# A change to a kernel

A Trainium2 kernel in Tile for eight cores. Each change is traced through the code before it is run; then its result is given, and at the end why.

## The inputs

From the reference program:

~~~python
D_MODEL = 2048
BATCH = 1
SEQ = 512
DEPTH = 1
D_MIX = D_MODEL
M_WIDTH = D_MIX // 2
M_HEADS = 4
M_HEAD_V = M_WIDTH // M_HEADS
M_HEAD_QK = M_HEAD_V // 2
M_CONV = 4
M_CHUNK = 64
S5_CH = D_MIX - M_WIDTH
S5_GROUP_CH = 16
S5_GROUPS = S5_CH // S5_GROUP_CH
S5_STATE = 64
D_FF = 5504
F_CONV = 3
EPS = 1e-6
C_XM = M_WIDTH
C_V = M_WIDTH
C_O = M_WIDTH
C_I = M_HEADS
C_F = M_HEADS
C_U = S5_CH
IN_COLS = C_XM + C_V + C_O + C_I + C_F + C_U
SPLITS = (C_XM, C_XM + C_V, C_XM + C_V + C_O, C_XM + C_V + C_O + C_I, C_XM + C_V + C_O + C_I + C_F)
kernel_name = "hybrid_mlstm_s5_convffn"
f32 = jnp.float32
_first_inputs = setup_float32
_narrow_inputs = setup_float32
~~~

The reference program's inputs, by name, type and shape, before any split over the cores:

~~~text
x: bfloat16 [1, 512, 2048]
norm_mix_g: bfloat16 [1, 2048]
w_in: bfloat16 [1, 2048, 4104]
m_conv_w: bfloat16 [1, 4, 1024]
m_conv_b: bfloat16 [1, 1024]
w_q: bfloat16 [1, 4, 256, 128]
w_k: bfloat16 [1, 4, 256, 128]
m_i_bias: bfloat16 [1, 4]
m_f_bias: bfloat16 [1, 4]
m_head_g: bfloat16 [1, 1024]
m_skip: bfloat16 [1, 1024]
s5_a_re: bfloat16 [1, 64, 64]
s5_a_im: bfloat16 [1, 64, 64]
s5_log_dt: bfloat16 [1, 64]
s5_b_re: bfloat16 [1, 64, 64, 16]
s5_b_im: bfloat16 [1, 64, 64, 16]
s5_c_re: bfloat16 [1, 64, 16, 64]
s5_c_im: bfloat16 [1, 64, 16, 64]
s5_d: bfloat16 [1, 1024]
s5_w_glu: bfloat16 [1, 1024, 1024]
s5_b_glu: bfloat16 [1, 1024]
w_out: bfloat16 [1, 2048, 2048]
norm_ffn_g: bfloat16 [1, 2048]
w_gate: bfloat16 [1, 2048, 5504]
w_val: bfloat16 [1, 2048, 5504]
f_conv_w: bfloat16 [1, 3, 5504]
f_conv_b: bfloat16 [1, 5504]
w_down: bfloat16 [1, 5504, 2048]
norm_final_g: bfloat16 [2048]
~~~

## The kernel

This version passes the check below. Parts that the changes do not touch are left out, as marked.

~~~python
import math
import concourse.bass as bass
from concourse import mybir
G8 = [list(range(8))]
AF = mybir.ActivationFunctionType
OP = mybir.AluOpType
BF = mybir.dt.bfloat16
F32 = mybir.dt.float32
I32 = mybir.dt.int32
EIGHT = ("core_a", "core_b", "hbm")
HEAD = ("core_a", "core_b")
NH = 2
TH = 256
KC = 8
NCH = TH // KC
FJ = 5
# ... lines 17 to 47 left out
def kernel(tc, ins, outs):
    nc = tc.nc
    out = outs[0]
    V, S, PL, PE, SY = nc.vector, nc.scalar, nc.gpsimd, nc.tensor, nc.sync
# ... lines 52 to 55 left out
    es = ExitStack()
    with es:
# ... lines 58 to 63 left out
        def T(shape, dt, name, tag=None):
            return cp.tile(shape, dt, name=name, tag=tag or name)
        def W(shape, dt, name, bufs=1):
            return wk.tile(shape, dt, name=name, bufs=bufs)
        def L(shape, dt, name, bufs=2):
            return late[0].tile(shape, dt, name=name, bufs=bufs)
        def accum(name="A"):
            return pA.tile([128, 512], F32, name="A")
        def mix(name="M"):
            return pM.tile([128, 512], F32, name="M")
# ... lines 74 to 77 left out
        def gather(dst, src, stream, pat="R p f -> S p R f"):
            with tc.collective(replica_groups=G8, shared_outs=[dst], sems=1, stream=stream) as cc:
                (r,) = cc.sems
                inc = cc.remote_dma_broadcast_einops(dst, src, remote_sem=r, repeat=pat)
                cc.wait_inc(r, inc, acquire=[dst])
        are = T([128, 4], BF, "are")
# ... lines 84 to 89 left out
        SY.dma_start(out=xt_tok[0], in_=xv[0])
        S.dma_start(out=are[:], in_=ins["s5_a_re"][0].rearrange("(q g) p -> (g p) q", g=2))
        SY.dma_start(out=xt_tok[1], in_=xv[1])
        S.dma_start(out=aim[:], in_=ins["s5_a_im"][0].rearrange("(q g) p -> (g p) q", g=2))
        for g in range(2):
            S.dma_start(out=ldt[g * 64:g * 64 + 64, :], in_=dview[g:g + 1, :].partition_broadcast(64))
        NR = 56
        NA = 16
        NB = 27
        prmb = T([NB - NA, 128], BF, "prmb")
        prmc = T([NR - NB, 128], BF, "prmc")
# ... lines 101 to 112 left out
        SY.dma_start(out=prma[0:16, :], in_=ins["norm_mix_g"][0].rearrange("(k p) -> k p", p=128))
        SY.dma_start(out=wu, in_=wiv[:, :, bass.ds(own * 128 + 3080, 128)])
        SY.dma_start(out=bre[:], in_=ins["s5_b_re"][0].rearrange("(q g) p c -> (g p) q c", g=2))
        SY.dma_start(out=bim[:], in_=ins["s5_b_im"][0].rearrange("(q g) p c -> (g p) q c", g=2))
        SY.dma_start(out=cre[:], in_=ins["s5_c_re"][0].rearrange("g c p -> (g c) p"))
        SY.dma_start(out=cim[:], in_=ins["s5_c_im"][0].rearrange("g c p -> (g c) p"))
        SY.dma_start(out=wxm, in_=wiv[:, :, bass.ds(hd2 * 256, 256)])
        wv = T([128, 16, 264], BF, "wv")
        SY.dma_start(out=wv[:, :, 0:256], in_=wiv[:, :, bass.ds(hd2 * 256 + 1024, 256)])
        SY.dma_start(out=wv[:, :, 256:264], in_=wiv[:, :, 3072:3080])
        ifb = T([128, 2], BF, "ifb")
        def late_params():
            def prm(r0, n, src, w=128):
                SY.dma_start(out=prmc[r0 - NB:r0 - NB + n, 0:w], in_=src)
            prm(27, 1, ins["m_head_g"][:, :])
            prm(28, 1, ins["m_skip"][:, :])
            prm(29, 1, ins["s5_b_glu"][:, :])
            prm(30, 2, ins["norm_ffn_g"][0].rearrange("(k p) -> k p", p=128))
            for t in range(3):
                prm(32 + t * 5, 5, ins["f_conv_w"][0, t, 0:640].rearrange("(j p) -> j p", p=128))
            prm(47, 3, ins["f_conv_w"][0][:, 640:688], FR)
            prm(50, 5, ins["f_conv_b"][0, 0:640].rearrange("(j p) -> j p", p=128))
            prm(55, 1, ins["f_conv_b"][:, 640:688], FR)
        SY.dma_start(out=xt_tok[2], in_=xv[2])
        SY.dma_start(out=xt_tok[3], in_=xv[3])
        wqk = T([128, 2, 2, 128], BF, "wqk")
        for i, nm in enumerate(("w_q", "w_k")):
            SY.dma_start(out=wqk[:, i], in_=ins[nm][0, 0].rearrange("(b p) f -> p b f", b=2))
        wo = T([128, 16, 128], BF, "wo")
        SY.dma_start(out=wo[:], in_=wiv[:, :, bass.ds(own * 128 + 2048, 128)])
        wglu = T([128, 8, 128], BF, "wglu")
        SY.dma_start(out=wglu[:], in_=ins["s5_w_glu"][0].rearrange("(k p) f -> p k f", p=128))
        xown = T([128, 4, 256], BF, "xown")
        SY.dma_start(out=xown[:], in_=ins["x"][0].rearrange("(t p) d -> p t d", p=128)[:, :, bass.ds(own * 256, 256)])
        wout = T([128, 16, 256], BF, "wout")
        SY.dma_start(out=wout[:], in_=ins["w_out"][0].rearrange("(k p) f -> p k f", p=128))
        gfr = T([128, 256], BF, "gfr")
        gv = ins["w_gate"][0].rearrange("(k p) f -> p k f", p=128)
        lv = ins["w_val"][0].rearrange("(k p) f -> p k f", p=128)
        dv = ins["w_down"][0].rearrange("(r x) f -> r x f", r=8)
        wg = [T([128, 16, 256], BF, "wga"), None]
        wl = [T([128, 16, 256], BF, "wla"), None]
# ... lines 155 to 157 left out
        def hold(dma, after):
            tc.add_manual_dep(
                dma.ins, after.ins.name,
                mybir.DependencyInfo(mybir.DependencyClass.Sync, mybir.DependencyReason.SCHED_ONLY),
                reason="let the exchange go first")
# ... lines 163 to 173 stand in the diff
            hold(SY.dma_start(out=wc[0][:, :, 0:176], in_=gv[:, :, 512:688]), after)
            hold(SY.dma_start(out=wc[0][:, :, 240:416], in_=lv[:, :, 512:688]), after)
            PL.tensor_copy(wc[0][:, :, 192:240], wc[0][:, :, 368:416])
        def load_down(r0, n, tag, after):
            w = T([128, n, FJ, 256], BF, f"wd{r0}", tag)
            for i in range(n):
                wd[r0 + i] = w[:, i]
                hold(SY.dma_start(out=w[:, i], in_=dv[r0 + i, 0:640].rearrange("(j p) f -> p j f", p=128)), after)
        def load_down_r(after):
            wdr[0] = T([FR, 8, 256], BF, "wdr", "wo")
            hold(SY.dma_start(out=wdr[0][:], in_=dv[:, 640:688].rearrange("r p f -> p r f")), after)
            hold(SY.dma_start(out=gfr[:], in_=ins["norm_final_g"].rearrange("(o f) -> o f", o=1).partition_broadcast(128)), after)
        idb = T([128, 128], BF, "idb")
        PL.memset(idb[:], 1.0)
        PL.affine_select(idb[:], idb[:], pattern=[[-1, 128]], compare_op=OP.is_equal, fill=0.0, base=0, channel_multiplier=1)
        idf = T([128, 128], F32, "idf")
        PL.memset(idf[:], 1.0)
        PL.affine_select(idf[:], idf[:], pattern=[[-1, 128]], compare_op=OP.is_equal, fill=0.0, base=0, channel_multiplier=1)
        triu = T([128, 128], F32, "triu")
        PL.memset(triu[:], 1.0)
        PL.affine_select(triu[:], triu[:], pattern=[[1, 128]], compare_op=OP.is_ge, fill=0.0, base=0, channel_multiplier=-1)
        onf = T([128, 128], F32, "onf")
        V.memset(onf[:], 1.0)
        onb = T([128, 128], BF, "onb")
        V.memset(onb[:], 1.0)
# ... lines 199 to 207 left out
        PL.iota(mi[:, 0:9], pattern=[[1, 9]], base=0, channel_multiplier=0)
        PL.iota(mi[:, 9:74], pattern=[[8, 65]], base=-8, channel_multiplier=0)
        PL.dma_start(out=prmb[0:8, :], in_=ins["m_conv_w"][:, :, :].flatten().rearrange("(r p) -> r p", p=128))
        PL.dma_start(out=prmb[8:10, :], in_=ins["m_conv_b"][0].rearrange("(i p) -> i p", i=2))
        PL.dma_start(out=prmb[10:11, :], in_=ins["s5_d"][:, :])
        for i, nm in enumerate(("m_i_bias", "m_f_bias")):
            PL.dma_start(out=ifb[:, i:i + 1], in_=ins[nm][:, :].partition_broadcast(128))
        PL.memset(prmc[:], 0.0)
        pca = T([128, NA], F32, "pca")
        pcb = T([128, NB - NA], F32, "pcb")
        pcc = T([128, NR - NB], F32, "pcc")
        def params(src, dst):
            n = src.shape[0]
            pp = tps()
            PE.transpose(pp[:, 0:n], src[:], idb[0:n, 0:n])
            V.tensor_copy(dst[:], pp[:, 0:n])
        def cols(i, n, P=128):
            t, o = (pca, 0) if i < NA else (pcb, NA) if i < NB else (pcc, NB)
            return t[0:P, i - o:i - o + n]
        def col(i, P=128):
            return cols(i, 1, P)
        stat = T([128, 4, 2], F32, "stat")
# ... lines 230 to 237 stand in the diff
                    for k in range(4):
                        PE.transpose(pv[:, k, t * 128:t * 128 + 128], xt_tok[2 * h + t][:, (kk * 4 + k) * 128:(kk * 4 + k + 1) * 128], idb[:])
                for k in range(4):
                    d = kk * 4 + k
                    if k % 2:
# ... lines 243 to 253 stand in the diff
                ms = W([128, 1], F32, "ms")
                V.tensor_tensor(ms[:], stat[:, t, 0:1], stat[:, t, 1:2], op=OP.add)
# ... lines 256 to 263 stand in the diff
        CA = T([128, KC, 2, 4, 32], BF, "CA")
        rho0 = T([128, 2, 4, NCH + 1], F32, "rho0")
        trig = T([128, 2, 4, NP], F32, "trig")
        sctx = ExitStack()
        st = sctx.enter_context(tc.sbuf_pool(name="st", bufs=1))
        Es = [st.tile([128, KC, 2, 4, 2, 16], BF, name="E")]
        V.memset(Es[0][:], 0.0)
        V.memset(Kt[:], 0.0)
        CT = st.tile([128, 2, 4, 2, 16], BF, name="CT")
        V.memset(CT[:], 0.0)
        V.memset(CA[:], 0.0)
        def X(shape, dt, name):
            return st.tile(shape, dt, name=name)
        def s5_a():
            dt_ = X([128, 4], F32, "dt_")
            S.activation(dt_[:], ldt[:], AF.Exp)
# ... lines 280 to 292 left out
            prod = T([128, 2, 4, NP], F32, "prod", "mG")
            V.tensor_tensor(prod[:, 1], bc(xt[:].unsqueeze(2), [128, 4, NP]), bc(mf[:].unsqueeze(1), [128, 4, NP]), op=OP.mult)
            V.tensor_scalar(prod[:, 0], prod[:, 1], 0.25, None, op0=OP.add)
            rnd = T([128, 2, 4, NP], F32, "rnd", "sG")
# ... lines 297 to 313 left out
            P = X([128, 2, 4, 9], F32, "P")
# ... lines 315 to 350 left out
        def s5_b(P, F):
            E = Es[0]
            def fj(r):
                return bc(F[:, r].rearrange("p q j -> p j q").unsqueeze(3), [128, KC, 4, 16])
            def bb(b):
                return bc(b[:].unsqueeze(1), [128, KC, 4, 16])
            for eng, ri, (b1, b2), op in ((V, 0, (bre, bim), OP.subtract), (PL, 1, (bim, bre), OP.add)):
                e1 = T([128, KC, 4, 16], F32, f"e1{ri}", f"hx{2 * ri}")
                e2 = T([128, KC, 4, 16], F32, f"e2{ri}", f"hx{2 * ri + 1}")
                eng.tensor_tensor(e1[:], fj(0), bb(b1), op=OP.mult)
                eng.tensor_tensor(e2[:], fj(1), bb(b2), op=OP.mult)
# ... lines 362 to 367 stand in the diff
                for j in range(4):
                    for ri in range(2):
                        PE.transpose(pv[:, j, ri, :], E[:, hh * 4 + j, ri].rearrange("p q g c -> p (q g c)"), idb[:])
                (V.tensor_copy if hh else S.copy)(ET[:, hh * 4:hh * 4 + 4], pv)
        def s5_c(P):
            E = Es[0]
            Cm = X([128, 2, 2, 64], BF, "Cm")
            for ri, c in enumerate((cre, cim)):
                S.copy(Cm[:, ri], bc(c[:].unsqueeze(1), [128, 2, 64]))
            p = tps()
            for ri in range(2):
                PE.transpose(p[:, ri * 128:ri * 128 + 128], Cm[:, ri].rearrange("p g s -> p (g s)"), idb[:])
            pcv = p[:, 0:256].rearrange("p (r q g c) -> p r q g c", r=2, q=4, g=2)
            CTc = X([128, 3, 4, 16], BF, "CTc")
            for g in range(2):
                sl = slice(64 * g, 64 * g + 64)
                V.tensor_copy(CTc[sl, 0:2], pcv[sl, :, :, g, :])
                S.copy(CT[sl, :, :, g, :], CTc[sl, 0:2])
            V.tensor_scalar(CTc[:, 2], CTc[:, 1], -1.0, None, op0=OP.mult)
            CTn = X([128, 4, 2, 16], BF, "CTn")
            S.mul(CTn[:], CT[:, 1], -1.0)
            def pw(r):
                return bc(P[:, r, :, 1:9].rearrange("p q t -> p t q").unsqueeze(3), [128, KC, 4, 16])
            def cc_(r):
                return bc(CTc[:, r].unsqueeze(1), [128, KC, 4, 16])
            CA5 = CA[:].rearrange("p t r q (g c) -> p t r q g c", g=2)
            for eng, ri, (x1, x2) in ((V, 0, (0, 1)), (PL, 1, (2, 0))):
                c1 = T([128, KC, 4, 16], F32, f"c1{ri}", f"hx{2 * ri}")
                c2 = T([128, KC, 4, 16], F32, f"c2{ri}", f"hx{2 * ri + 1}")
                eng.tensor_tensor(c1[:], pw(0), cc_(x1), op=OP.mult)
                eng.tensor_tensor(c2[:], pw(1), cc_(x2), op=OP.mult)
                for g in range(2):
                    sl = slice(64 * g, 64 * g + 64)
                    if ri == 0:
# ... lines 402 to 407 stand in the diff
                    for q in range(4):
                        PE.matmul(
                            pk[32 * q:32 * q + 32, j * 32:j * 32 + 32],
                            E[:, j, ri, q].rearrange("p g c -> p (g c)"),
                            CT[:, 0, q].rearrange("p g c -> p (g c)") if ri == 0 else CTn[:, q].rearrange("p g c -> p (g c)"),
                            start=(ri == 0), stop=(ri == 1), tile_position=(0, 32 * q),
# ... lines 414 to 421 stand in the diff
        gts = [T([128, 2, 2, 4], F32, f"gts{h}") for h in range(NH)]
        tho = [T([128, TH], BF, f"tho{h}") for h in range(NH)]
        last_mm = [None]
        def proj_u(h):
            p = accum()
            for k in range(16):
                last_mm[0] = PE.matmul(p[:, 0:TH], wu[:, k, :], xT[h][:, k, :], start=(k == 0), stop=(k == 15))
            V.tensor_tensor(uP[h][:], p[:, 0:TH].rearrange("p (k s) -> p s k", s=KC), rsr[h][:].rearrange("p (k s) -> p s k", s=KC), op=OP.mult)
        def proj_xm(h):
            p = accum()
            for i in range(2):
# ... lines 433 to 440 stand in the diff
                r = rst[:, 2 * h + t:2 * h + t + 1]
                S.mul(gts[h][:, t].rearrange("p a b -> p (a b)"), p[:, 256:264], r)
                S.mul(vv[h][:, t].rearrange("p a b -> p (a b)"), p[:, 0:256], r)
        def proj_o(h):
            p = accum()
            for k in range(16):
                PE.matmul(p[:, 0:TH], wo[:, k, :], xT[h][:, k, :], start=(k == 0), stop=(k == 15))
            to = W([128, TH], F32, "to")
            V.tensor_tensor(to[:], p[:, 0:TH], rsr[h][:], op=OP.mult)
            S.activation(tho[h][:], to[:], AF.Tanh, scale=0.5)
        zin = T([128, 2, 4, NCH + 1], F32, "zin")
        zs = [T([128, 2, 4, NCH + 1], F32, f"zs{h}") for h in range(NH)]
        yg = [T([128, TH], BF, f"yg{h}") for h in range(NH)]
        yG, mG, sG = [None] * 2, [None] * 2, [None] * 2
        def s5(h):
            t1 = W([128, 2, 4, NCH], F32, "zt1")
            t2 = W([128, 2, 4, NCH], F32, "zt2")
            pvs = [mix() for q in range(4)]
            for ri in range(2):
                for s in range(KC):
                    for q in range(4):
                        sl = slice(32 * q, 32 * q + 32)
                        PE.matmul(pvs[q][:, ri * NCH:ri * NCH + NCH], ET[sl, KC - 1 - s, ri, :], uP[h][sl, s, :],
                                  start=(s == 0), stop=(s == KC - 1), tile_position=(32 * q, 0))
            k0 = 9 + NCH * h
            for q in range(4):
                pq = pvs[q][:, 0:2 * NCH].rearrange("p (r k) -> p r k", r=2)
                for tt, cs in ((t1, 0), (t2, 1)):
                    V.tensor_tensor(tt[:, :, q, :], pq, bc(trig[:, cs, q, k0 + 1:k0 + 1 + NCH].unsqueeze(1), [128, 2, NCH]), op=OP.mult)
            V.tensor_tensor(zin[:, 0, :, 1:], t1[:, 0], t2[:, 1], op=OP.add)
            V.tensor_tensor(zin[:, 1, :, 1:], t1[:, 1], t2[:, 0], op=OP.subtract)
            if h == 0:
                V.memset(zin[:, :, :, 0:1], 0.0)
            else:
                V.tensor_copy(zin[:, :, :, 0:1], zs[h - 1][:, :, :, NCH:NCH + 1])
            V.tensor_tensor_scan(
                zs[h][:].rearrange("p r q k -> p (r q k)"), rho0[:].rearrange("p r q k -> p (r q k)"),
                zin[:].rearrange("p r q k -> p (r q k)"), 0.0, op0=OP.mult, op1=OP.add)
            z = zs[h][:, :, :, 0:NCH]
            for tt, cs in ((t1, 0), (t2, 1)):
                V.tensor_tensor(tt[:], z, bc(trig[:, cs, :, k0:k0 + NCH].unsqueeze(1), [128, 2, 4, NCH]), op=OP.mult)
# ... lines 482 to 487 stand in the diff
                PE.matmul(py[:, j * NCH:TH], Kt[:, j, :], uf[:, 0:(KC - j) * NCH], start=(j == 0), stop=False, skip_group_check=True)
            for t in range(KC):
                for ri in range(2):
                    for q in range(4):
                        PE.matmul(py[32 * q:32 * q + 32, t * NCH:t * NCH + NCH], CA[:, t, ri, q, :], sb[:, ri, q, :],
# ... lines 493 to 501 stand in the diff
                V.tensor_scalar(hb[:], col(29), 0.5, None, op0=OP.mult)
            p = accum()
            for r in range(8):
                PE.matmul(p[:, 0:TH], wglu[:, r, :], yG[h][:, r, :], start=(r == 0), stop=(r == 7))
            tg = W([128, TH], F32, "tg")
            S.activation(tg[:], p[:, 0:TH], AF.Tanh, scale=0.5, bias=hb[:])
# ... lines 508 to 524 stand in the diff
        lf = [T([128, 2], F32, f"lf{h}") for h in range(NH)]
        av = [T([128, 2], F32, f"av{h}") for h in range(NH)]
        ab = [T([128, 2], F32, f"ab{h}") for h in range(NH)]
        Am = [T([128, TH], F32, f"Am{h}") for h in range(NH)]
        LS = math.log(128.0 ** -0.5)
        def mlstm_conv(h):
            p = mix()
            for i in range(2):
                for t in range(4):
                    PE.matmul(p[:, i * TH:i * TH + TH], dgw[:, i, t, :], xms[:, i, h * TH + t:h * TH + t + TH], start=(t == 0), stop=(t == 3))
            th = W([128, 2, TH], F32, "cth")
            sx = W([128, 2, TH], F32, "csx")
            for i in range(2):
# ... lines 538 to 543 stand in the diff
                    PE.matmul(p[:, i * TH:i * TH + TH], wqk[:, i, b, :], cc2[h][:, b, :], start=(b == 0), stop=(b == 1))
            S.copy(qk[h][:].rearrange("p a b -> p (a b)"), p[:])
        def mlstm_gates(h):
            gi = W([128, 2, 2], F32, "gi")
            V.tensor_tensor(gi[:], gts[h][:, :, :, bass.ds(head, 1)].squeeze(3), bc(ifb[:].unsqueeze(1), [128, 2, 2]), op=OP.add)
            ii, ff = gi[:, :, 0], gi[:, :, 1]
            af = W([128, 2], F32, "af")
            V.scalar_tensor_tensor(af[:], ff, -1.0, ff, op0=OP.mult, op1=OP.max)
            tf = W([128, 2], F32, "tf")
            S.activation(tf[:], af[:], AF.Tanh, scale=0.5)
            S.activation(tf[:], tf[:], AF.Ln, scale=0.5, bias=half[:])
            V.scalar_tensor_tensor(lf[h][:], ff, 0.0, tf[:], op0=OP.min, op1=OP.add)
            p = mix()
            prev = [lf[g][:, t:t + 1] for g in range(h + 1) for t in range(2)]
            for t in range(2):
                n = 2 * h + t
                PE.matmul(p[:, t:t + 1], triu[:], lf[h][:, t:t + 1], start=True, stop=(n == 0))
                for m in range(n):
                    PE.matmul(p[:, t:t + 1], onf[:], prev[m], start=False, stop=(m == n - 1))
            bs = W([128, 2], F32, "bs")
# ... lines 564 to 574 stand in the diff
            Em = W([128, TH], F32, "Em")
            V.tensor_tensor(Em[:], p[:, TH:2 * TH], Am[h][:], op=OP.add)
# ... lines 577 to 589 stand in the diff
                ps = mix()
                PE.matmul(ps[:, i0:TH], qk[g][:, 1, t * 128:t * 128 + 128], qk[h][:, 0, i0:TH], start=True, stop=True)
# ... lines 592 to 608 stand in the diff
                    PE.matmul(pq[:, t:t + 1], sq[:, i, t * 128:t * 128 + 128], c256[:], start=(i == 0), stop=(i == 2))
# ... lines 610 to 620 stand in the diff
            V.tensor_scalar(skc[:], cc2[h][:].rearrange("p a b -> p (a b)")[:, bass.ds(par * TH, TH)], gsc[:, 1:2], None, op0=OP.mult)
            t1 = W([128, TH], F32, "mt1")
            V.tensor_tensor(t1[:], pn[:, bass.ds(par * TH, TH)], rr[:], op=OP.mult)
            V.scalar_tensor_tensor(t1[:], t1[:], gsc[:, 0:1], skc[:], op0=OP.mult, op1=OP.add)
            mm = T([128, TH], BF, f"mm{h}")
# ... lines 626 to 631 stand in the diff
        x1k = [None] * 4
        xG = [None] * 2
        stG = [T([128, 8, 2], F32, f"stG{h}") for h in range(NH)]
        rsF = [T([128, TH], BF, f"rsF{h}") for h in range(NH)]
        def resid_setup():
            p = tps()
            pv = p.rearrange("p (c t) -> p c t", c=2)
            for t in range(4):
                for c in range(2):
                    PE.transpose(pv[:, c, t * 128:t * 128 + 128], xown[:, t, c * 128:c * 128 + 128], idb[:])
# ... lines 642 to 653 stand in the diff
            xG[h] = T([128, 8, 2, TH], BF, f"xG{h}", f"xT{h}")
            gather(xG[h][:].rearrange("p r c t -> p r (c t)"), xm_[:].rearrange("p c t -> p (c t)"), "x")
            x1[h] = L([128, 2, TH], F32, "x1", 1)
# ... lines 657 to 662 stand in the diff
                    PE.matmul(ps[:, t:t + 1], sq[:, c, t * 128:t * 128 + 128], onb[:, 0:1], start=(c == 0), stop=(c == 1))
# ... lines 664 to 670 stand in the diff
            V.tensor_scalar(sm[:], sm[:], 1.0 / 2048, 1e-6, op0=OP.mult, op1=OP.add)
            PL.tensor_tensor(sm[:], sm[:], mhalf[:, 0:2], op=OP.pow)
            pr = mix()
            for t in range(2):
                dg = W([128, 128], F32, f"dr{t}")
                V.tensor_scalar(dg[:], idf[:], sm[:, t:t + 1], None, op0=OP.mult)
                PE.matmul(pr[:, t * 128:t * 128 + 128], onf[:], dg[:], start=True, stop=True)
            S.copy(rsF[h][:], pr[:, 0:TH])
        def resid_back(h):
            for t in range(2):
                p = mix()
                for c in range(2):
                    PE.transpose(p[:, c * 128:c * 128 + 128], x1[h][:, c, t * 128:t * 128 + 128], idf[:])
                x1k[2 * h + t] = T([128, 256], F32, f"x1k{2 * h + t}", ("cc0", "cc1", "qk0", "qk1")[2 * h + t])
                S.copy(x1k[2 * h + t][:], p[:, 0:256])
        glb = [None] * (FJ + 1)
        hG = [[None] * (FJ + 1) for h in range(NH)]
        HTAG = (("hx0", "hx1", "hx2", "hx3", "ET", "yG"), ("mG", "hx0", "hx1", "hx2", "hx3", "ET"))
        GTAG = ("zs0", "zs1", "zin", "rho0", "Am0", "Am1")
        def ffn(h, j):
            p = accum()
            P = 128 if j < FJ else FR
            if h == 0:
                glb[j] = T([128, 2 + 512], BF, f"glb{j}", GTAG[j])
                PL.memset(glb[j][:, 0:2], 0.0)
            if j < FJ:
                for n in range(2):
                    for k in range(16):
                        w = (wg, wl)[n][j // 2][:, k, (j % 2) * 128:(j % 2) * 128 + 128] if j < 4 else wc[0][:, k, n * 240:n * 240 + 128]
                        last_mm[0] = PE.matmul(p[:, n * TH:n * TH + TH], w, xG[h][:, k // 2, k % 2, :], start=(k == 0), stop=(k == 15))
                pg, pl = p[:, 0:TH], p[:, TH:2 * TH]
                wi = [col(32 + t * 5 + j) for t in range(3)]
                bi = col(50 + j)
            else:
                for k in range(16):
                    last_mm[0] = PE.matmul(p[0:112, 0:TH], wc[0][:, k, 128:240], xG[h][:, k // 2, k % 2, :], start=(k == 0), stop=(k == 15))
                vs = L([FR, TH], F32, "vs")
                S.copy(vs[:], p[64:112, 0:TH])
                pg, pl = p[0:FR, 0:TH], vs[:]
                wi = [col(47 + t, FR) for t in range(3)]
                bi = col(55, FR)
            return p, pg, pl, wi, bi, P
        def ffn_e(h, j, st):
            p, pg, pl, wi, bi, P = st
            g = glb[j]
            o = h * TH
            V.tensor_tensor(g[0:P, 2 + o:2 + o + TH], pg, rsF[h][0:P, :], op=OP.mult)
            a = L([128, TH], F32, "fa")
            S.activation(a[0:P], g[0:P, 2 + o:2 + o + TH], AF.Identity, scale=wi[2], bias=bi)
            V.scalar_tensor_tensor(a[0:P], g[0:P, 1 + o:1 + o + TH], wi[1], a[0:P], op0=OP.mult, op1=OP.add)
            V.scalar_tensor_tensor(a[0:P], g[0:P, o:o + TH], wi[0], a[0:P], op0=OP.mult, op1=OP.add)
            ge = L([128, TH], BF, "ge")
            S.activation(ge[0:P], a[0:P], AF.Gelu_apprx_tanh)
            V.tensor_tensor(ge[0:P], ge[0:P], rsF[h][0:P, :], op=OP.mult)
            hd = L([128, TH], BF, "hid", 3)
            V.tensor_tensor(hd[0:P], ge[0:P], pl, op=OP.mult)
            hG[h][j] = T([128 if j < FJ else FR, 8, TH], BF, f"hG{h}_{j}", HTAG[h][j])
            gather(hG[h][j][:], hd[0:P], "h")
        def down(t):
            h, tl = t // 2, t % 2
            p = accum()
            n = 0
            for j in range(FJ + 1):
                for r in range(8):
                    rhs = wd[r][:, j, :] if j < FJ else wdr[0][:, r, :]
                    PE.matmul(p[:, 0:256], hG[h][j][:, r, tl * 128:tl * 128 + 128], rhs, start=(n == 0), stop=(n == 8 * FJ + 7))
# ... lines 737 to 741 left out
            S.activation(jk[:], x2[:], AF.Square, accum_out=msg[:, 128:129])
# ... lines 743 to 745 left out
            sm = L([128, 1], F32, "osum")
            V.tensor_reduce(sm[:], oG[:, :, 128:129].rearrange("p r o -> p o r"), axis=mybir.AxisListType.X, op=OP.add)
            V.tensor_scalar(sm[:], sm[:], 1.0 / 2048, 1e-6, op0=OP.mult, op1=OP.add)
            PL.tensor_tensor(sm[:], sm[:], mhalf[:, 0:1], op=OP.pow)
# ... lines 750 to 812 stand in the diff
            ffn_e(1, j, ffn(1, j))
        for t in range(2, 4):
            down(t)
~~~

## The check

Each version is built for the chip and then run in the instruction-level simulator with its race detector on. The run must end, and the outputs must be finite and agree with the reference within bounds. A version can fail by a data race, a semaphore race, a deadlock, NaN or inf, wrong values, a read of memory that it has not written, or a refusal by the build. The simulator fills memory that was never written with NaN and refuses most reads of bytes that still belong to an earlier tile. Tile gives a tile its slot at its first write; tiles of one tag take their slots in the order in which the code first writes them, while other ready work may be reordered; a deadlock over slots is found when the kernel is built. The race detector takes semaphore waits and drains, with what follows from them, as order. Queue order serves between TensorE's matmuls and transposes, except in the row-tile case below; on another engine it does not order a compute instruction's write after an earlier compute instruction's read, whatever the distance. It also counts as data races, when nothing orders them, two engines on one PSUM bank and 32-partition quadrant, reads included; two matmuls from different row tiles of one tiling mode into one bank and quadrant; and two Pool instructions in which different Q7 cores both read or both write the same 16 partitions, the cores being counted from each operand's start partition. A wait on an engine's compute instruction covers its earlier compute instructions. Most reads of SBUF or PSUM bytes last written under another tensor's name are refused, padding included.

## Change 1, to the kernel above

~~~diff
--- before.py
+++ after.py
@@ -163,11 +163,11 @@
         def load_ffn_a():
             SY.dma_start(out=wg[0][:], in_=gv[:, :, 0:256])
             SY.dma_start(out=wl[0][:], in_=lv[:, :, 0:256])
-        def load_ffn_b():
+        def load_ffn_b(a0, a1):
             wg[1] = T([128, 16, 256], BF, "wgb", "xtok0")
             wl[1] = T([128, 16, 256], BF, "wlb", "xtok1")
-            SY.dma_start(out=wg[1][:], in_=gv[:, :, 256:512])
-            SY.dma_start(out=wl[1][:], in_=lv[:, :, 256:512])
+            hold(SY.dma_start(out=wg[1][:], in_=gv[:, :, 256:512]), a0)
+            hold(SY.dma_start(out=wl[1][:], in_=lv[:, :, 256:512]), a1)
         def load_ffn_c(after):
             wc[0] = T([128, 16, 416], BF, "wgc", "wux")
             PL.memset(wc[0][:, :, 176:192], 0.0)
@@ -230,8 +230,8 @@
         rst = T([128, 4], F32, "rst")
         xT = [T([128, 16, TH], BF, f"xT{h}") for h in range(NH)]
         rsr = [T([128, TH], F32, f"rsr{h}") for h in range(NH)]
-        def norm_x(h):
-            for kk in range(4):
+        def norm_x(h, kks=range(4)):
+            for kk in kks:
                 p = pM.tile([128, 1024], BF, name="M")
                 pv = p.rearrange("p (k t) -> p k t", k=4)
                 for t in range(2):
@@ -243,11 +243,11 @@
                         S.activation(xT[h][:, d, :], pv[:, k, :], AF.Identity, scale=col(d))
                     else:
                         V.tensor_scalar(xT[h][:, d, :], pv[:, k, :], col(d), None, op0=OP.mult)
-        def stat_x(h):
-            pr = mix()
+        def stat_v(h):
+            dgs = []
             for t in (2 * h, 2 * h + 1):
                 xx = xt_tok[t]
-                jj = T([128, 2, 1024], BF, f"junk{t}", "yG")
+                jj = T([128, 2, 1024], BF, f"junk{t}", "junk")
                 j1, j2 = jj[:, 0], jj[:, 1]
                 S.activation(j1, xx[:, 0:1024], AF.Square, accum_out=stat[:, t, 0:1])
                 V.scalar_tensor_tensor(j2, xx[:, 1024:2048], 1.0, xx[:, 1024:2048], op0=OP.mult, op1=OP.mult, accum_out=stat[:, t, 1:2])
@@ -256,8 +256,13 @@
                 V.tensor_scalar(ms[:], ms[:], 1.0 / 2048, 1e-6, op0=OP.mult, op1=OP.add)
                 PL.tensor_tensor(rst[:, t:t + 1], ms[:], mhalf[:, 0:1], op=OP.pow)
                 dg = W([128, 128], F32, f"dx{t % 2}")
-                V.tensor_scalar(dg[:], idf[:], rst[:, t:t + 1], None, op0=OP.mult)
-                PE.matmul(pr[:, (t % 2) * 128:(t % 2) * 128 + 128], onf[:], dg[:], start=True, stop=True)
+                PL.tensor_scalar(dg[:], idf[:], rst[:, t:t + 1], None, op0=OP.mult)
+                dgs.append(dg)
+            return dgs
+        def stat_p(h, dgs):
+            pr = mix()
+            for t in range(2):
+                PE.matmul(pr[:, t * 128:t * 128 + 128], onf[:], dgs[t][:], start=True, stop=True)
             S.copy(rsr[h][:], pr[:, 0:TH])
         Kt = T([128, KC, 128], BF, "Kt")
         ET = T([128, KC, 2, 128], BF, "ET")
@@ -362,6 +367,8 @@
                 for g in range(2):
                     sl = slice(64 * g, 64 * g + 64)
                     (V if g else eng).tensor_tensor(E[sl, :, ri, :, g, :], e1[sl], e2[sl], op=op)
+        def s5_bt():
+            E = Es[0]
             for hh in range(2):
                 p = tps()
                 pv = p.rearrange("p (j r s) -> p j r s", j=4, r=2)
@@ -402,6 +409,9 @@
                         V.tensor_tensor(CA5[sl, :, 0, :, g, :], c1[sl], c2[sl], op=OP.subtract)
                     else:
                         (V if g else PL).tensor_tensor(CA5[sl, :, 1, :, g, :], c1[sl], c2[sl], op=OP.subtract)
+            return CTn
+        def s5_k(CTn):
+            E = Es[0]
             pk = mix()
             for j in range(KC):
                 for ri in range(2):
@@ -414,8 +424,11 @@
                         )
             for q in range(4):
                 sl = slice(32 * q, 32 * q + 32)
-                V.tensor_copy(Kt[sl, :, sl], pk[sl, 0:256].rearrange("p (j c) -> p j c", j=KC))
+                (V.tensor_copy if q % 2 else S.copy)(Kt[sl, :, sl], pk[sl, 0:256].rearrange("p (j c) -> p j c", j=KC))
         uP = [T([128, KC, NCH], BF, f"uP{h}") for h in range(NH)]
+        def params_late():
+            params(prmc, pcc)
+            V.tensor_scalar(gsc[:], cols(27, 2), 0.5, None, op0=OP.mult)
         xms = T([128, 2, 3 + 512], BF, "xms")
         V.memset(xms[:, :, 0:3], 0.0)
         vv = [T([128, 2, 2, 128], BF, f"vv{h}") for h in range(NH)]
@@ -433,8 +446,8 @@
                 for k in range(16):
                     PE.matmul(p[:, i * TH:i * TH + TH], wxm[:, k, i * 128:i * 128 + 128], xT[h][:, k, :], start=(k == 0), stop=(k == 15))
             V.tensor_tensor(xms[:, :, 3 + TH * h:3 + TH * h + TH], p[:].rearrange("p (i t) -> p i t", i=2), bc(rsr[h][:].unsqueeze(1), [128, 2, TH]), op=OP.mult)
-        def proj_v(h):
-            for t in range(2):
+        def proj_v(h, ts=range(2)):
+            for t in ts:
                 p = accum()
                 for k in range(16):
                     last_mm[0] = PE.matmul(p[:, 0:264], xT[h][:, k, t * 128:t * 128 + 128], wv[:, k, :], start=(k == 0), stop=(k == 15))
@@ -482,6 +495,8 @@
             sb = W([128, 2, 4, NCH], BF, "sb")
             V.tensor_tensor(sb[:, 0], t1[:, 0], t2[:, 1], op=OP.subtract)
             V.tensor_tensor(sb[:, 1], t1[:, 1], t2[:, 0], op=OP.add)
+            return sb
+        def s5_y(h, sb):
             py = accum()
             uf = uP[h][:].rearrange("p s k -> p (s k)")
             for j in range(KC):
@@ -493,9 +508,10 @@
                                   start=False, stop=(t == KC - 1 and ri == 1), tile_position=(0, 32 * q), skip_group_check=True)
             y2 = W([128, TH], F32, "y2")
             V.scalar_tensor_tensor(y2[:], uf, col(26), py[:, 0:TH], op0=OP.mult, op1=OP.add)
-            S.activation(yg[h][:], y2[:], AF.Gelu_apprx_tanh)
+            yi = S.activation(yg[h][:], y2[:], AF.Gelu_apprx_tanh)
             yG[h] = T([128, 8, TH], BF, f"yG{h}", "yG")
             gather(yG[h][:], yg[h][:], "y")
+            return yi
         hb = T([128, 1], F32, "hb")
         def glu(h):
             if h == 0:
@@ -508,17 +524,18 @@
             yh = W([128, TH], F32, "yh")
             V.tensor_scalar(yh[:], yg[h][:], 0.5, None, op0=OP.mult)
             sm = T([128, TH], BF, f"sm{h}")
-            V.scalar_tensor_tensor(sm[:].rearrange("p (k s) -> p s k", s=KC), tg[:].rearrange("p (s k) -> p s k", s=KC), 1.0,
+            si = V.scalar_tensor_tensor(sm[:].rearrange("p (k s) -> p s k", s=KC), tg[:].rearrange("p (s k) -> p s k", s=KC), 1.0,
                                    yh[:].rearrange("p (s k) -> p s k", s=KC), op0=OP.add, op1=OP.mult)
             sG[h] = T([128, 8, TH], BF, f"sG{h}", "sG")
             gather(sG[h][:], sm[:], "s")
+            return si
         dgw = T([128, 2, 4, 128], BF, "dgw")
         hcb = T([128, 2], F32, "hcb")
         gsc = T([128, 2], F32, "gsc")
         def mlstm_setup():
             for i in range(2):
                 for t in range(4):
-                    V.tensor_scalar(dgw[:, i, t, :], idb[:], col(16 + 2 * t + i), None, op0=OP.mult)
+                    PL.tensor_scalar(dgw[:, i, t, :], idb[:], col(16 + 2 * t + i), None, op0=OP.mult)
             V.tensor_scalar(hcb[:], cols(24, 2), 0.5, None, op0=OP.mult)
         cc2 = [T([128, 2, TH], BF, f"cc{h}") for h in range(NH)]
         qk = [T([128, 2, TH], BF, f"qk{h}") for h in range(NH)]
@@ -538,6 +555,7 @@
                 S.activation(th[:, i], p[:, i * TH:i * TH + TH], AF.Tanh, scale=0.5, bias=hcb[:, i:i + 1])
                 S.activation(sx[:, i], p[:, i * TH:i * TH + TH], AF.Identity, scale=0.5, bias=hcb[:, i:i + 1])
             V.scalar_tensor_tensor(cc2[h][:], th[:], 1.0, sx[:], op0=OP.add, op1=OP.mult)
+        def mlstm_qk(h):
             p = mix()
             for i in range(2):
                 for b in range(2):
@@ -564,11 +582,17 @@
             V.tensor_copy(bs[:], p[:, 0:2])
             V.tensor_tensor(av[h][:], ii, bs[:], op=OP.subtract)
             V.tensor_scalar(ab[h][:], av[h][:], LS, None, op0=OP.add)
-            p = mix()
+            dgs = {}
             for n, src in enumerate((av[h], bs)):
                 for t in range(2):
-                    dg = W([128, 128], F32, f"dg{n}{t}")
-                    V.tensor_scalar(dg[:], idf[:], src[:, t:t + 1], None, op0=OP.mult)
+                    dgs[n, t] = W([128, 128], F32, f"dg{n}{t}")
+                    (V if n else PL).tensor_scalar(dgs[n, t][:], idf[:], src[:, t:t + 1], None, op0=OP.mult)
+            return dgs
+        def mlstm_gates2(h, dgs):
+            p = mix()
+            for n in range(2):
+                for t in range(2):
+                    dg = dgs[n, t]
                     PE.matmul(p[:, n * TH + t * 128:n * TH + t * 128 + 128], onf[:], dg[:], start=True, stop=True)
             init = 0.0 if h == 0 else Am[h - 1][:, TH - 1:TH]
             V.tensor_tensor_scan(Am[h][:], zer[:], p[:, 0:TH], init, op0=OP.max, op1=OP.max)
@@ -577,13 +601,12 @@
             S.activation(Em[:], Em[:], AF.Exp, scale=-1.0)
             return Em
         def mlstm_attn(h, Em):
-            pn, pd = mix(), mix()
             njt = 2 * h + 2
             prs = []
             for jt in range(njt):
                 g, t = jt // 2, jt % 2
                 i0 = max(0, jt * 128 - h * TH)
-                w = W([128, TH], BF, "wexp")
+                w = W([128, TH], BF, "wexp", 2)
                 S.activation(w[:, i0:TH], Am[h][:, i0:TH], AF.Exp, scale=-1.0, bias=ab[g][:, t:t + 1])
                 if g == h:
                     PL.affine_select(w[:, i0:i0 + 128], w[:, i0:i0 + 128], pattern=[[1, 128]], compare_op=OP.is_ge, fill=0.0, base=0, channel_multiplier=-1)
@@ -592,17 +615,21 @@
                 st_ = wk.tile([128, TH], BF, name="sT", bufs=4)
                 V.tensor_tensor(st_[:, i0:TH], ps[:, i0:TH], w[:, i0:TH], op=OP.mult)
                 prs.append((st_, g, t, i0))
+                if jt % 2:
+                    yield
+            pd, pn = mix(), mix()
+            for n, (st_, g, t, i0) in enumerate(prs):
+                PE.matmul(pd[:, i0:TH], onb[:], st_[:, i0:TH], start=(n == 0), stop=(n == njt - 1), skip_group_check=True)
             for vt in range(2):
                 for n, (st_, g, t, i0) in enumerate(prs):
                     PE.matmul(pn[:, vt * TH + i0:vt * TH + TH], vv[g][:, t, vt, :], st_[:, i0:TH], start=(n == 0), stop=(n == njt - 1), skip_group_check=True)
-            for n, (st_, g, t, i0) in enumerate(prs):
-                PE.matmul(pd[:, i0:TH], onb[:], st_[:, i0:TH], start=(n == 0), stop=(n == njt - 1), skip_group_check=True)
             D = W([128, TH], F32, "D")
             S.activation(D[:], pd[:, 0:TH], AF.Abs)
             V.tensor_tensor(D[:], D[:], Em[:], op=OP.max)
             sq = W([128, 3, TH], BF, "sq")
             S.activation(sq[:, 0:2].rearrange("p a b -> p (a b)"), pn[:], AF.Square)
             S.activation(sq[:, 2], D[:], AF.Square, scale=math.sqrt(2e-6))
+            yield
             pq = mix()
             for t in range(2):
                 for i in range(3):
@@ -610,11 +637,15 @@
             rs = W([128, 2], F32, "rs")
             V.tensor_scalar(rs[:], pq[:, 0:2], 1e-37, None, op0=OP.max)
             PL.tensor_tensor(rs[:], rs[:], mhalf[:, 0:2], op=OP.pow)
-            pr = mix()
+            dgs = []
             for t in range(2):
                 dg = W([128, 128], F32, f"dr{t}")
                 V.tensor_scalar(dg[:], idf[:], rs[:, t:t + 1], None, op0=OP.mult)
-                PE.matmul(pr[:, t * 128:t * 128 + 128], onf[:], dg[:], start=True, stop=True)
+                dgs.append(dg)
+            yield
+            pr = mix()
+            for t in range(2):
+                PE.matmul(pr[:, t * 128:t * 128 + 128], onf[:], dgs[t][:], start=True, stop=True)
             rr = W([128, TH], F32, "rrep")
             S.copy(rr[:], pr[:, 0:TH])
             skc = W([128, TH], F32, "skc")
@@ -626,6 +657,7 @@
             V.scalar_tensor_tensor(mm[:], tho[h][:], 1.0, t1[:], op0=OP.add, op1=OP.mult)
             mG[h] = T([128, 8, TH], BF, f"mG{h}", "mG")
             gather(mG[h][:], mm[:], "m")
+            yield
         xres = T([128, 2, 512], BF, "xres")
         xrg = T([128, 2, 512], BF, "xrg")
         x1 = [None] * 2
@@ -642,12 +674,17 @@
             S.copy(xres[:], pv)
             for c in range(2):
                 V.tensor_scalar(xrg[:, c, :], xres[:, c, :], col(30 + c), None, op0=OP.mult)
+        pouts = [None] * 2
+        def outp_m(h):
+            p = pouts[h] = accum()
+            for c in range(2):
+                for k in range(8):
+                    PE.matmul(p[:, c * TH:c * TH + TH], wout[:, k, c * 128:c * 128 + 128], mG[h][:, k, :], start=(k == 0 and c == 0), stop=False, skip_group_check=True)
         def outp(h):
-            p = accum()
+            p = pouts[h]
             for c in range(2):
-                for k in range(16):
-                    src = mG[h] if k < 8 else sG[h]
-                    PE.matmul(p[:, c * TH:c * TH + TH], wout[:, k, c * 128:c * 128 + 128], src[:, k % 8, :], start=(k == 0), stop=(k == 15))
+                for k in range(8, 16):
+                    PE.matmul(p[:, c * TH:c * TH + TH], wout[:, k, c * 128:c * 128 + 128], sG[h][:, k % 8, :], start=False, stop=(k == 15), skip_group_check=True)
             xm_ = T([128, 2, TH], BF, f"xmsg{h}")
             for c in range(2):
                 V.scalar_tensor_tensor(xm_[:, c], p[:, c * TH:c * TH + TH], col(30 + c), xrg[:, c, h * TH:h * TH + TH], op0=OP.mult, op1=OP.add)
@@ -657,6 +694,8 @@
             V.tensor_tensor(x1[h][:], p[:].rearrange("p (c t) -> p c t", c=2), xres[:, :, h * TH:h * TH + TH], op=OP.add)
             sq = W([128, 2, TH], BF, "xsq")
             sqi = S.activation(sq[:], x1[h][:], AF.Square)
+            return sqi, sq
+        def outp_t(h, sq):
             ps = mix()
             for t in range(2):
                 for c in range(2):
@@ -664,7 +703,6 @@
             ss = T([128, 2], F32, f"ss{h}")
             V.tensor_copy(ss[:], ps[:, 0:2])
             gather(stG[h][:], ss[:], "t")
-            return sqi
         def outp_b(h):
             sm = W([128, 2], F32, "ssum")
             V.tensor_reduce(sm[:], stG[h][:].rearrange("p r t -> p t r"), axis=mybir.AxisListType.X, op=OP.add)
@@ -750,63 +788,90 @@
             ot = T([128, 8, 256], BF, f"ot{t}", "sG")
             V.tensor_scalar(ot[:], oG[:, :, 0:128].bitcast(BF), sm[:], None, op0=OP.mult)
             SY.dma_start(out=out[0, t * 128:t * 128 + 128, :], in_=ot[:].rearrange("p r f -> p (r f)"))
+        es.enter_context(tc.manual_schedule(engines={mybir.EngineType.PE}))
         P_, F_ = s5_a()
         params(prma, pca)
         norm_x(0)
-        stat_x(0)
+        dx0 = stat_v(0)
         s5_b(P_, F_)
         proj_u(0)
-        with tc.issue_after(last_mm[0].ins):
-            params(prmb, pcb)
+        stat_p(0, dx0)
+        params(prmb, pcb)
         mlstm_setup()
         proj_xm(0)
         late_params()
-        s5_c(P_)
+        s5_bt()
+        proj_v(0, [0])
+        sb0 = s5(0)
+        mlstm_conv(0)
+        CTn = s5_c(P_)
+        proj_v(0, [1])
+        g0 = mlstm_gates(0)
+        mlstm_qk(0)
+        s5_k(CTn)
+        proj_o(0)
+        load_ffn_a()
+        E0 = mlstm_gates2(0, g0)
+        yi0 = s5_y(0, sb0)
+        dx1 = stat_v(1)
+        norm_x(1, [0, 1])
+        at0 = mlstm_attn(0, E0)
+        next(at0)
+        norm_x(1, [2, 3])
+        next(at0)
         sctx.close()
         late[0] = es.enter_context(tc.sbuf_pool(name="lt", bufs=1, reuse_waits="tile"))
-        mlstm_conv(0)
-        proj_v(0)
-        E0 = mlstm_gates(0)
-        norm_x(1)
-        stat_x(1)
-        with tc.issue_after(last_mm[0].ins):
-            params(prmc, pcc)
-        V.tensor_scalar(gsc[:], cols(27, 2), 0.5, None, op0=OP.mult)
-        s5(0)
-        load_ffn_a()
-        load_ffn_b()
-        proj_o(0)
-        mlstm_attn(0, E0)
+        stat_p(1, dx1)
         proj_u(1)
-        s5(1)
+        next(at0)
+        params_late()
         proj_xm(1)
-        glu(0)
+        next(at0)
+        si0 = glu(0)
+        load_ffn_b(yi0, si0)
+        resid_setup()
+        proj_v(1, [0])
+        outp_m(0)
+        proj_v(1, [1])
+        go0, sq0 = outp(0)
+        sb1 = s5(1)
+        proj_o(1)
+        outp_t(0, sq0)
         mlstm_conv(1)
-        resid_setup()
-        proj_v(1)
-        E1 = mlstm_gates(1)
-        go0 = outp(0)
-        proj_o(1)
+        g1 = mlstm_gates(1)
+        yi1 = s5_y(1, sb1)
+        mlstm_qk(1)
         load_ffn_c(go0)
         load_down(6, 2, "CA", go0)
         load_down(0, 3, "wv", go0)
         load_down_r(go0)
-        mlstm_attn(1, E1)
+        E1 = mlstm_gates2(1, g1)
+        at1 = mlstm_attn(1, E1)
+        next(at1)
+        st = ffn(0, 0)
+        outp_b(0)
+        next(at1)
         glu(1)
-        st = ffn(0, 0)
-        with tc.issue_after(last_mm[0].ins):
-            outp_b(0)
+        next(at1)
         ffn_e(0, 0, st)
+        st = ffn(0, 1)
+        next(at1)
+        ffn_e(0, 1, st)
+        next(at1)
         resid_back(0)
-        go1 = outp(1)
+        ffn_e(0, 2, ffn(0, 2))
+        outp_m(1)
+        go1, sq1 = outp(1)
+        st = ffn(0, 3)
+        outp_t(1, sq1)
+        ffn_e(0, 3, st)
         load_down(3, 3, "wout", go1)
         resid_back(1)
-        for j in range(1, FJ + 1):
-            ffn_e(0, j, ffn(0, j))
-        st = ffn(1, 0)
-        with tc.issue_after(last_mm[0].ins):
-            outp_b(1)
-        ffn_e(1, 0, st)
+        st = ffn(0, 4)
+        outp_b(1)
+        ffn_e(0, 4, st)
+        ffn_e(0, 5, ffn(0, 5))
+        ffn_e(1, 0, ffn(1, 0))
         for t in range(2):
             down(t)
         for j in range(1, FJ + 1):
~~~

### Trace

1. Hunks in diff order.
 - `load_ffn_b(a0, a1)`: the two loads into tags `xtok0` and `xtok1` get `hold`s.
 - `norm_x(h, kks)`: the loop can be split.
 - `stat_x` is split into `stat_v` (squares, `rst`, `dg`) and `stat_p` (matmul, write of `rsr[h]`). `junk` moves from tag `yG` to its own tag, and `dg` moves to Pool.
 - `s5_b` loses its transposes to `s5_bt`; `s5_c` loses `pk` and `Kt` to `s5_k`; the `Kt` copies alternate Scalar and Vector.
 - `params_late` is new; `proj_v` takes `ts`.
 - `s5` is split into `s5` and `s5_y`; `glu` returns `si`; `dgw` moves to Pool.
 - `mlstm_conv`/`mlstm_qk` and `mlstm_gates`/`mlstm_gates2` are split.
 - `mlstm_attn` becomes a generator, with `wexp` at 2 buffers.
 - `outp` is split into `outp_m`, `outp` and `outp_t`.
 - The main sequence is reordered, with a manual schedule for PE.

2. `load_ffn_b(yi0, si0)`: `wgb` and `wlb` reuse `xtok0` and `xtok1`, last read in the `norm_x` and `stat_v` calls for h = 0 and h = 1, all earlier. `yi0` and `si0` come from `s5_y(0)` and `glu(0)`, also earlier. Neither needs these weights, so no cycle appears.

3. `stat_v`: `jj` is [128, 2, 1024] in bf16, 4096 bytes a partition, now in a tag of its own. The pool total cannot be formed from the printed lines. `PL.tensor_scalar(dg[:], idf[:], rst[:, t:t + 1], ...)` has SBUF operands only, all starting at partition 0, so each Q7 core reads its own partitions. GpSimd may not touch PSUM, and it does not here.

4. `stat_p(h, dgs)` holds the only printed write of `rsr[h]`: `S.copy(rsr[h][:], pr[:, 0:TH])`. Who reads `rsr[h]`, and when? The readers are `proj_u`, `proj_xm` and `proj_o`. In `proj_u` the line is `V.tensor_tensor(uP[h][:], p[:, 0:TH]..., rsr[h][:].rearrange("p (k s) -> p s k", s=KC), op=OP.mult)`.

5. Main sequence for h = 0: `dx0 = stat_v(0)`, `s5_b(P_, F_)`, `proj_u(0)`, `stat_p(0, dx0)`. The Vector multiply inside `proj_u(0)` is therefore traced before the Scalar copy that fills `rsr[0]`. The old sequence was `stat_x(0)`, `s5_b`, `proj_u(0)`, with the fill first. Could reordering repair it? Dependencies follow trace order, so the copy becomes a write after that read and is ordered behind it. `rsr` is a list of two tiles, each with its own tag (`rsr0`, `rsr1`), and no printed line writes `rsr0` earlier; its creation writes nothing. At the multiply, 256 fp32 per partition of `rsr0` have never been written.

6. For h = 1 the order is `stat_p(1, dx1)`, then `proj_u(1)`, so `rsr[1]` is filled first. `proj_xm(0)` and `proj_o(0)` also come after `stat_p(0, dx0)`. Only the multiply in `proj_u(0)` is exposed.

7. `s5_bt()` runs before `s5(0)`, so `ET` is written before its matmuls. `s5_k(CTn)` runs before `s5_y(0)`, and `Kt` and `CA` are ready there. `E`, `CT` and `CTn` are last read in `s5_k`, ahead of `sctx.close()`. In `s5_k` the Scalar and Vector copies of `pk` take different `sl`, hence different quadrants of one bank, which the Trainium skill's PSUM page reports as clean.

8. `params_late()` precedes the fourth `next(at0)`, which reads `gsc`; it also precedes `glu(0)` (`col(29)`), `resid_setup` (`col(30 + c)`) and `ffn`. No early read of `pcc` is found in the printed lines.

9. Generator counts. For h = 0, `njt` is 2: yields come after jt = 1, after `sq`, after `dgs` and after the gather, four in all against four `next(at0)`. For h = 1, `njt` is 4: yields come after jt = 1 and jt = 3, then three more, five against five `next(at1)`. `mG[0]` exists before `outp_m(0)` and `mG[1]` before `outp_m(1)`. `sT` needs at most 4 live tiles and has 4. `dr0` and `dr1` are written in stage 4 of `at1` and read in stage 5; `outp_b(0)` comes before stage 2, `outp_b(1)` after stage 5.

10. `outp_m`: `start=(k == 0 and c == 0)`. The first matmul clears the bits of the bank. Columns 256 to 511 then find clear bits at c = 1, k = 0 and are overwritten, later trips add, and `outp` continues with `start=False`. This is the one-`first_mm` idiom of the Trainium skill's PSUM page for groups on disjoint columns. The sum is right.

11. PSUM slots under the fixed PE order: `outp_m(0)` holds one accumulator across `proj_v(1, [1])`, and `ffn(0, 0)` holds one across `glu(1)`, so two slots of `A` are needed. `pn` holds one `M` slot from stage 2 to stage 4 of `at0`; `s5(1)`, which needs four at once, runs later. The pool sizes are left out, so no finding rests on them.

12. Tag reuse: `x1k0` and `x1k1` take `cc0` and `cc1` after the fifth `next(at1)`; `wd6` takes `CA` after `s5_y(1)`; `wdr` takes `wo` after `proj_o(1)`; `xG0` takes `xT0` after the last h = 0 projection. In each case every printed reader stands before the new writer.

13. The certain fault is in step 5: it holds on every schedule, because the only fill of `rsr[0]` is traced after its first read. Whether the builder or the simulator reports it, the event is a read of bytes never written. NaN in `uP[0]` would only follow from that read. The slot and space questions are merely possible. The version is expected to fail at the read of `rsr[0]` in `proj_u(0)`.

Verdict before the run: it reads memory that it has not written, or goes out of bounds (chance of passing: 4 in 100).

### Result

The version read memory that it had not written, or went out of bounds.

~~~text
concourse.bass_interp.WorkerFailure: Worker process crashed during simulation: 1 (exit code 1), 2 (exit code 1), 3 (exit code 1), 4 (exit code 1), 5 (exit code 1), 6 (exit code 1), 7 (exit code 1), 8 (exit code 1)
Worker 1 raised RuntimeError: Attempt to read data for sbuf tensor rsr0_196 (id: 46) accessed memory that's uninitialized
(The other workers' errors are in this exception's `raised`, and on stderr.)
~~~

## Trying a fix

Step 5 found this fault: `rsr0_196` is `rsr[0]`, multiplied in `proj_u(0)` before `stat_p(0, dx0)` fills it. The fill has to be traced ahead of that multiply; swapping the two calls supplies it and matches the sound order for h = 1 in step 6.

~~~diff
--- before.py
+++ after.py
@@ -795,6 +795,6 @@
         dx0 = stat_v(0)
         s5_b(P_, F_)
+        stat_p(0, dx0)
         proj_u(0)
-        stat_p(0, dx0)
         params(prmb, pcb)
         mlstm_setup()
~~~

`S.copy` now fills all 256 columns of `rsr[0]` before the multiply, which becomes an ordinary read after a write. TensorE must wait for `dx0` first, but `dx0` depends only on earlier work, so no cycle appears. The risk is a fault the early stop hid, in the PSUM slots under the manual order or in the reused tags. The build had already completed with nearly the same order, so a pass is likely. Chance of passing: 77 in 100.

The patched version passed the check.

The run confirms that with the fill issued first the whole program passes, so no second fault was hidden; it was not run on a chip. The patch cures the fault. It gives up one part of the change: in the fixed PE order the two `stat_p` matmuls now precede the 16 of `proj_u(0)`, so those 16 cannot overlap the wait for `dx0`. Calling `stat_p` inside `proj_u`, between the last matmul and the multiply, would keep that.

## Why change 1 failed

Tile takes its dependencies from the order in which the code issues accesses, so a fill issued after a read waits for that read, and no schedule can put it first. The two runs, whose code differs only in the order of these two calls, bear this out. Before the change `stat_x(0)` protected the multiply. A chip would be harmed (not run): it would scale by whatever bytes lay in the tile, and `uP[0]` would be wrong.

The trace in hindsight. The verdict before the run was right, and step 5 decided it. Recounted: 256 columns, and four and five yields, hold. Steps 3 and 11 left the pool sizes open, because the lines that give them are left out. The pass of the patched version settles the doubts on space and PSUM slots for its own order: the swap adds no tile and moves only one short-lived `M` slot ahead of `proj_u(0)`.

To carry over. When a function is split so that a tile's fill and its use can be called separately, find the first reader in the new call order and check that the fill is issued before it; Tile orders conflicting accesses as the code issues them and will not move a write ahead of an earlier read of the same bytes.
